# FFN down projection on the tensor engine: early first-half matmuls for two output chunks, and the regrouped loop with its semaphore counts

A Trainium2 kernel in raw Bass, reviewed for correctness before it was run.

## The reference

~~~python
import jax, jax.numpy as jnp
from jax import lax
import numpy as np
D_MODEL = 1024
BATCH = 1
SEQ = 1024
DEPTH = 2
DEC_BATCH = 8
DEC_SEQ = 1
PAST_LEN = 4096
PAGE_SIZE = 128
N_A_LAYERS = DEPTH // 2
N_B_LAYERS = DEPTH - N_A_LAYERS
HEAD_DIM = 64
A_GROUPS = ((128, 1), (512, 4), (2048, 16))
N_GROUPS = len(A_GROUPS)
A_HEADS = D_MODEL // (2 * HEAD_DIM)
B_HEADS = D_MODEL // HEAD_DIM
B_KV_HEADS = 2
B_WINDOW = 128
D_FF = 2816
CONV_W = 3
ROPE_THETA = 10000.0
EPS = 1e-6
BLOCK = 128
kernel_name = "yoco_dilated_swa_sink_convffn_step"
def rms_norm(x, g):
    xf = x.astype(jnp.float32)
    y = xf * lax.rsqrt(jnp.mean(xf * xf, axis=-1, keepdims=True) + EPS)
    return (y * g.astype(jnp.float32)).astype(x.dtype)
def rope(x, pos):
    half = HEAD_DIM // 2
    inv_freq = ROPE_THETA ** (-jnp.arange(half, dtype=jnp.float32) / half)
    ang = pos.astype(jnp.float32)[:, None] * inv_freq[None, :]
    cos = jnp.cos(ang)[:, None, :]
    sin = jnp.sin(ang)[:, None, :]
    xf = x.astype(jnp.float32)
    x1, x2 = xf[..., :half], xf[..., half:]
    return jnp.concatenate([x1 * cos - x2 * sin, x2 * cos + x1 * sin], axis=-1).astype(x.dtype)
def softmax_lse(s):
    m = jnp.max(s, axis=-1, keepdims=True)
    e = jnp.exp(s - m)
    den = jnp.sum(e, axis=-1, keepdims=True)
    return e / den, (m + jnp.log(den))[..., 0]
def banded_attention(q, k, v, max_dist):
    n, L, H, hd = q.shape
    kvh = k.shape[2]
    rep = H // kvh
    blk = min(BLOCK, L)
    nb = -(-L // blk)
    pad = nb * blk - L
    qb = jnp.pad(q, ((0, 0), (0, pad), (0, 0), (0, 0))).reshape(n, nb, blk, kvh, rep, hd)
    span = max_dist + blk
    idx = jnp.arange(nb)[:, None] * blk + jnp.arange(span)[None, :]
    kpad = ((0, 0), (max_dist, pad), (0, 0), (0, 0))
    kb = jnp.pad(k, kpad)[:, idx]
    vb = jnp.pad(v, kpad)[:, idx]
    kpos = idx - max_dist
    qpos = jnp.arange(nb)[:, None] * blk + jnp.arange(blk)[None, :]
    dist = qpos[:, :, None] - kpos[:, None, :]
    valid = (dist >= 0) & (dist <= max_dist) & (kpos[:, None, :] >= 0)
    s = jnp.einsum('nbqgrd,nbkgd->nbgrqk', qb, kb).astype(jnp.float32) * (hd ** -0.5)
    s = jnp.where(valid[None, :, None, None], s, -jnp.inf)
    p, lse = softmax_lse(s)
    o = jnp.einsum('nbgrqk,nbkgd->nbqgrd', p.astype(v.dtype), vb)
    o = o.reshape(n, nb * blk, H, hd)[:, :L]
    lse = lse.transpose(0, 1, 4, 2, 3).reshape(n, nb * blk, H)[:, :L]
    return o, lse
def dilated_attention_prompt(q, k, v, window, dil):
    n, S, H, hd = q.shape
    L = S // dil
    def split(t):
        return t.reshape(n, L, dil, H, hd).transpose(0, 2, 1, 3, 4).reshape(n * dil, L, H, hd)
    o, lse = banded_attention(split(q), split(k), split(v), window // dil)
    o = o.reshape(n, dil, L, H, hd).transpose(0, 2, 1, 3, 4).reshape(n, S, H, hd)
    lse = lse.reshape(n, dil, L, H).transpose(0, 2, 1, 3).reshape(n, S, H)
    return o, lse
def dilated_attention_sample(q, k_new, v_new, kv_cache, window, dil):
    n, T, H, hd = q.shape
    wb = kv_cache.shape[2]
    kc = jnp.concatenate([kv_cache[:, 0].astype(k_new.dtype), k_new], axis=1)
    vc = jnp.concatenate([kv_cache[:, 1].astype(v_new.dtype), v_new], axis=1)
    m = jnp.arange(window // dil + 1)
    idx = wb + jnp.arange(T)[:, None] - m[None, :] * dil
    valid = idx >= 0
    idxc = jnp.maximum(idx, 0)
    kg = kc[:, idxc]
    vg = vc[:, idxc]
    s = jnp.einsum('nthd,ntmhd->nthm', q, kg).astype(jnp.float32) * (hd ** -0.5)
    s = jnp.where(valid[None, :, None, :], s, -jnp.inf)
    p, lse = softmax_lse(s)
    o = jnp.einsum('nthm,ntmhd->nthd', p.astype(vc.dtype), vg)
    new_cache = jnp.stack([kc[:, T:], vc[:, T:]], axis=1)
    return o, lse, new_cache
def a_mixer(hn, pos, caches, w_in, q_g, k_g, w_out):
    n, T, _ = hn.shape
    qkv = (hn @ w_in).reshape(n, T, 3, N_GROUPS, A_HEADS, HEAD_DIM)
    outs, lses, rows = [], [], []
    for g, (window, dil) in enumerate(A_GROUPS):
        q = rope(rms_norm(qkv[:, :, 0, g], q_g[g]), pos)
        k = rope(rms_norm(qkv[:, :, 1, g], k_g[g]), pos)
        v = qkv[:, :, 2, g]
        if caches is None:
            o, lse = dilated_attention_prompt(q, k, v, window, dil)
            keep = min(window, T)
            new = jnp.stack([k[:, T - keep:], v[:, T - keep:]], axis=1)
        else:
            o, lse, new = dilated_attention_sample(q, k, v, caches[g], window, dil)
        outs.append(o)
        lses.append(lse)
        rows.append(new)
    wts = jax.nn.softmax(jnp.stack(lses, axis=0), axis=0)
    o = jnp.einsum('gnthd,gnth->nthd', jnp.stack(outs, axis=0), wts.astype(outs[0].dtype))
    return o.reshape(n, T, A_HEADS * HEAD_DIM) @ w_out, rows
def shared_kv(h, pos, kv_norm_g, w_kv, k_norm_g):
    n, T, _ = h.shape
    kv = (rms_norm(h, kv_norm_g) @ w_kv).reshape(n, T, 2, B_KV_HEADS, HEAD_DIM)
    k = rope(rms_norm(kv[:, :, 0], k_norm_g), pos)
    return k, kv[:, :, 1]
def b_attention_sample(q, kc, vc, pos):
    n, T, H, hd = q.shape
    K = kc.shape[1]
    kpos = PAST_LEN + T - K + jnp.arange(K)
    dist = pos[:, None] - kpos[None, :]
    valid = (dist >= 0) & (dist < B_WINDOW)
    qg = q.reshape(n, T, B_KV_HEADS, H // B_KV_HEADS, hd)
    s = jnp.einsum('ntgrd,nkgd->ntgrk', qg, kc).astype(jnp.float32) * (hd ** -0.5)
    s = jnp.where(valid[None, :, None, None, :], s, -jnp.inf)
    p, lse = softmax_lse(s)
    o = jnp.einsum('ntgrk,nkgd->ntgrd', p.astype(vc.dtype), vc)
    return o.reshape(n, T, H, hd), lse.reshape(n, T, H)
def conv_ffn(hn, conv_state, w_up, conv_w, conv_b, w_down):
    T = hn.shape[1]
    u = hn @ w_up
    uc = jnp.concatenate([conv_state.astype(u.dtype), u], axis=1)
    c = sum((conv_w[j] * uc[:, j:j + T] for j in range(CONV_W)), conv_b)
    gate, val = jnp.split(c, 2, axis=-1)
    return (jax.nn.silu(gate) * val) @ w_down, uc[:, T:]
def trunk(x, sample, a_caches, b_cache, conv_state, attn_norm_g, ffn_norm_g, a_w_in, a_q_norm_g,
          a_k_norm_g, a_w_out, b_kv_norm_g, b_w_kv, b_k_norm_g, b_w_q, b_q_norm_g, b_sinks, b_w_out,
          ffn_w_up, ffn_conv_w, ffn_conv_b, ffn_w_down):
    n, T, _ = x.shape
    pos = (PAST_LEN if sample else 0) + jnp.arange(T)
    h = x
    new_a = [[] for _ in A_GROUPS]
    new_conv = []
    k_sh = v_sh = new_b = None
    for layer in range(DEPTH):
        hn = rms_norm(h, attn_norm_g[layer])
        if layer < N_A_LAYERS:
            caches = [c[layer] for c in a_caches] if sample else None
            mix, rows = a_mixer(hn, pos, caches, a_w_in[layer], a_q_norm_g[layer],
                                a_k_norm_g[layer], a_w_out[layer])
            for g in range(N_GROUPS):
                new_a[g].append(rows[g])
        else:
            if layer == N_A_LAYERS:
                k_sh, v_sh = shared_kv(h, pos, b_kv_norm_g, b_w_kv, b_k_norm_g)
                if sample:
                    k_sh = jnp.concatenate([b_cache[:, 0].astype(k_sh.dtype), k_sh], axis=1)
                    v_sh = jnp.concatenate([b_cache[:, 1].astype(v_sh.dtype), v_sh], axis=1)
                    new_b = jnp.stack([k_sh[:, T:], v_sh[:, T:]], axis=1)
                else:
                    keep = min(B_WINDOW, T)
                    new_b = jnp.stack([k_sh[:, T - keep:], v_sh[:, T - keep:]], axis=1)
            j = layer - N_A_LAYERS
            q = (hn @ b_w_q[j]).reshape(n, T, B_HEADS, HEAD_DIM)
            q = rope(rms_norm(q, b_q_norm_g[j]), pos)
            if sample:
                o, lse = b_attention_sample(q, k_sh, v_sh, pos)
            else:
                o, lse = banded_attention(q, k_sh, v_sh, B_WINDOW - 1)
            o = o * jax.nn.sigmoid(lse - b_sinks[j].astype(jnp.float32))[..., None].astype(o.dtype)
            mix = o.reshape(n, T, B_HEADS * HEAD_DIM) @ b_w_out[j]
        h = h + mix
        cs = conv_state[layer] if sample else jnp.zeros((n, CONV_W - 1, 2 * D_FF), h.dtype)
        f, ncs = conv_ffn(rms_norm(h, ffn_norm_g[layer]), cs, ffn_w_up[layer], ffn_conv_w[layer],
                          ffn_conv_b[layer], ffn_w_down[layer])
        h = h + f
        new_conv.append(ncs)
    a_out = [jnp.stack(r, axis=0) for r in new_a]
    return h, a_out, new_b, jnp.stack(new_conv, axis=0)
def setup_inputs(seed: int = 0) -> dict:
    key = jax.random.key(seed)
    ks = iter(jax.random.split(key, 40))
    def nrm(shape, scale):
        return scale * jax.random.normal(next(ks), shape, jnp.float32)
    def gain(shape):
        return 1.0 + 0.05 * jax.random.normal(next(ks), shape, jnp.float32)
    def a_cache(window):
        return nrm((N_A_LAYERS, DEC_BATCH, 2, min(window, PAST_LEN), A_HEADS, HEAD_DIM), 1.0)
    tap_bias = (jnp.arange(CONV_W) == CONV_W - 1).astype(jnp.float32)[None, :, None]
    return {
        "x_prompt": nrm((BATCH, SEQ, D_MODEL), 1.0),
        "x_sample": nrm((DEC_BATCH, DEC_SEQ, D_MODEL), 1.0),
        "cache_a_kv_w128": a_cache(A_GROUPS[0][0]),
        "cache_a_kv_w512": a_cache(A_GROUPS[1][0]),
        "cache_a_kv_w2048": a_cache(A_GROUPS[2][0]),
        "cache_b_kv": nrm((DEC_BATCH, 2, min(B_WINDOW, PAST_LEN), B_KV_HEADS, HEAD_DIM), 1.0),
        "state_ffn_conv": nrm((DEPTH, DEC_BATCH, CONV_W - 1, 2 * D_FF), 1.0),
        "attn_norm_g": gain((DEPTH, D_MODEL)),
        "ffn_norm_g": gain((DEPTH, D_MODEL)),
        "a_w_in": nrm((N_A_LAYERS, D_MODEL, 3 * N_GROUPS * A_HEADS * HEAD_DIM), D_MODEL ** -0.5),
        "a_q_norm_g": gain((N_A_LAYERS, N_GROUPS, HEAD_DIM)),
        "a_k_norm_g": gain((N_A_LAYERS, N_GROUPS, HEAD_DIM)),
        "a_w_out": nrm((N_A_LAYERS, A_HEADS * HEAD_DIM, D_MODEL), (A_HEADS * HEAD_DIM) ** -0.5),
        "b_kv_norm_g": gain((D_MODEL,)),
        "b_w_kv": nrm((D_MODEL, 2 * B_KV_HEADS * HEAD_DIM), D_MODEL ** -0.5),
        "b_k_norm_g": gain((HEAD_DIM,)),
        "b_w_q": nrm((N_B_LAYERS, D_MODEL, B_HEADS * HEAD_DIM), D_MODEL ** -0.5),
        "b_q_norm_g": gain((N_B_LAYERS, HEAD_DIM)),
        "b_sinks": nrm((N_B_LAYERS, B_HEADS), 1.0),
        "b_w_out": nrm((N_B_LAYERS, B_HEADS * HEAD_DIM, D_MODEL), (B_HEADS * HEAD_DIM) ** -0.5),
        "ffn_w_up": nrm((DEPTH, D_MODEL, 2 * D_FF), D_MODEL ** -0.5),
        "ffn_conv_w": nrm((DEPTH, CONV_W, 2 * D_FF), 0.3) + tap_bias,
        "ffn_conv_b": nrm((DEPTH, 2 * D_FF), 0.02),
        "ffn_w_down": nrm((DEPTH, D_FF, D_MODEL), D_FF ** -0.5),
    }
def reference(x_prompt, x_sample, cache_a_kv_w128, cache_a_kv_w512, cache_a_kv_w2048, cache_b_kv,
              state_ffn_conv, attn_norm_g, ffn_norm_g, a_w_in, a_q_norm_g, a_k_norm_g, a_w_out,
              b_kv_norm_g, b_w_kv, b_k_norm_g, b_w_q, b_q_norm_g, b_sinks, b_w_out,
              ffn_w_up, ffn_conv_w, ffn_conv_b, ffn_w_down):
    weights = (attn_norm_g, ffn_norm_g, a_w_in, a_q_norm_g, a_k_norm_g, a_w_out, b_kv_norm_g,
               b_w_kv, b_k_norm_g, b_w_q, b_q_norm_g, b_sinks, b_w_out,
               ffn_w_up, ffn_conv_w, ffn_conv_b, ffn_w_down)
    y_prompt, a_p, b_p, conv_p = trunk(x_prompt, False, None, None, None, *weights)
    y_sample, a_s, b_s, conv_s = trunk(
        x_sample, True, (cache_a_kv_w128, cache_a_kv_w512, cache_a_kv_w2048),
        cache_b_kv, state_ffn_conv, *weights)
    return (y_prompt, y_sample, a_p[0], a_s[0], a_p[1], a_s[1], a_p[2], a_s[2], b_p, b_s, conv_p, conv_s)
_drawn_inputs = setup_inputs
def setup_inputs(seed=0):
    import zlib
    import numpy as np
    out = dict(_drawn_inputs(seed))
    spreads = {}
    factors = {'a_q_norm_g': 7.068, 'b_q_norm_g': 8.0, 'b_sinks': 7.785}
    for name, (base, spread) in spreads.items():
        noise = np.random.default_rng([zlib.crc32(name.encode()), seed]).standard_normal(out[name].shape)
        drawn = base * np.exp(spread * noise) if base else spread * noise
        out[name] = __import__('jax').numpy.asarray(drawn.astype(out[name].dtype))
    for name, factor in factors.items():
        out[name] = (out[name] * factor).astype(out[name].dtype)
    return out
~~~

## The kernel before

This version passed the check below.

Parts that the change does not touch are left out, as marked.

~~~python
from contextlib import ExitStack
import numpy as np
import concourse.bass as bass
from concourse import mybir
F32 = mybir.dt.float32
F32R = mybir.dt.float32r
BF16 = mybir.dt.bfloat16
ALU = mybir.AluOpType
ACT = mybir.ActivationFunctionType
AX_X = mybir.AxisListType.X
P = 128
D = 1024
KC = D // P
SEQ = 1024
NS = 8
T = SEQ + NS
NT = 3
TH = T // NT
HD = 64
DFF = 2816
FC = DFF // P
PAST = 4096
GROUPS = ((128, 1), (512, 4), (2048, 16))
NG = len(GROUPS)
A_PAIRS = 4
B_CHUNKS = 8
EPS = 1e-6
SCALE = HD ** -0.5
MASKED = -1e30
RING = 3
BODY = 6
A_CHUNKS = 36
NTILE = SEQ // P
U_QKV = RING
U_AOUT = U_QKV + A_CHUNKS
U_FFN0 = U_AOUT + 4
FFN_TURNS = FC // 2
FFN_UNITS = 6 * FFN_TURNS
U_KV = U_FFN0 + FFN_UNITS
U_BQ = U_KV + 2
U_BOUT = U_BQ + B_CHUNKS
U_FFN1 = U_BOUT + 8
U_END = U_FFN1 + FFN_UNITS
C_ID, C_ONES, C_E64, C_E128, C_BLK, C_ROT = 0, 128, 256, 264, 272, 400
C_MQ, C_MK = 528, 1040
C_COS, C_SIN = 1552, 1552 + T
C_END = C_SIN + T
CUR, PREV_A, BOTH, PREV_B = range(4)
# ... lines 49 to 94 left out
def batch_tokens(x, g, kind, blocks):
# ... lines 96 to 98 left out
    if g == 1:
        s = x.rearrange("p (n s) -> p s n", s=4)
        return s[:, 0:4, P:2 * P] if kind == PREV_A else s[:, t0 // 2:t0 // 2 + 2, :]
    return x.rearrange("p (n s) -> p s n", s=8)[:, t0:t0 + 4, :]
def build(nc, a, outs):
    with ExitStack() as ctx:
        def sb(name, shape, dt=F32):
            return ctx.enter_context(nc.sbuf_tensor(name, shape, dt))
        def sem(name):
            return ctx.enter_context(nc.semaphore(name))
# ... lines 109 to 111 left out
        w_raw = sb("w_raw", [P, RING, 1024])
        w_hi = sb("w_hi", [P, RING, 1024], F32R)
        w_lo = sb("w_lo", [P, RING, 1024], F32R)
        f_hi = sb("f_hi", [P, 2, T], F32R)
        f_lo = sb("f_lo", [P, 2, T], F32R)
        cst = sb("cst", [P, C_BLK])
        head_ops = sb("head_ops", [P, 2, P], F32R)
# ... lines 119 to 135 left out
        ARENA = 10800
        arena = sb("arena", [P, ARENA])
        acc = ctx.enter_context(nc.psum_tensor("acc", [P, 6, 512], F32))
        aux = ctx.enter_context(nc.psum_tensor("aux", [P, 2, 512], F32))
# ... lines 140 to 142 left out
        def carve(*sizes):
# ... lines 144 to 147 left out
            assert at <= ARENA, at
            return views
        scratch = nc.dram_tensor("scratch", [46, P, T], F32).ap()
        ident_in = sem("ident_in")
# ... lines 152 to 165 left out
        lo_ready = sem("lo_ready")
        w_used = sem("w_used")
        n_sq = sem("n_sq")
        n_mm = sem("n_mm")
# ... lines 170 to 186 left out
        stored = [sem(f"stored{i}") for i in range(2)]
        res_full = sem("res_full")
        h_added = sem("h_added")
        up_evac = sem("up_evac")
        conv_step = sem("conv_step")
        conv_out = sem("conv_out")
        e_ready = sem("e_ready")
        f_raw = sem("f_raw")
        fhi_ready = sem("fhi_ready")
        flo_ready = sem("flo_ready")
        d_done = sem("d_done")
        tail_turned = sem("tail_turned")
# ... lines 199 to 231 left out
        SA, SB = Attn("a"), Attn("b")
# ... lines 233 to 245 left out
        ZA, ZB = Sample("sa"), Sample("sb")
        MA, MB = Mixer(NG), Mixer(1)
        PV0 = {id(MA): 0, id(MB): 2 * len(MB.batches)}
        def unit_at(u0, m=0, i=0):
            assert m % RING == 0
            if m:
                return u0 % RING, u0 + m * i, u0 // RING + (m // RING) * i
            return u0 % RING, u0, u0 // RING
        def load(sp, src, u0, m=0, i=0):
            slot, u, _ = unit_at(u0, m, i)
# ... lines 256 to 258 left out
        def split_hi(act, u0, m=0, i=0):
            slot, u, use = unit_at(u0, m, i)
            act.wait_ge(w_landed[slot], 16 * use)
            act.wait_ge(w_used, u - RING + 1)
            act.copy(w_hi[:, slot, :], w_raw[:, slot, :]).then_inc(hi_ready, 1)
        def split_ahead(act, u0, m=0, i=0):
            if m or u0 + 2 < U_END:
                split_hi(act, u0 + 2, m, i)
        def split_lo(pool, u0, m=0, i=0):
            slot, u, _ = unit_at(u0, m, i)
            pool.wait_ge(hi_ready, u + 1)
            pool.tensor_tensor(w_lo[:, slot, :], w_raw[:, slot, :], w_hi[:, slot, :].bitcast(F32),
                               ALU.subtract).then_inc(lo_ready, 1)
        def units_pool(pool, u0, u1):
# ... lines 273 to 276 left out
            for u in range(u0 + RING * loops, u1):
                split_lo(pool, u)
        def product(pe, out, whi, wlo, ahi, alo, first, last):
            pe.matmul(out, whi, ahi, start=first, stop=False)
            pe.matmul(out, whi, alo, start=False, stop=False)
            return pe.matmul(out, wlo, ahi, start=False, stop=last)
        def normed_product(pe, slot, n):
            w1 = w_hi[:, slot, :].rearrange("p (k n) -> p k n", n=P)
            w2 = w_lo[:, slot, :].rearrange("p (k n) -> p k n", n=P)
            for j in range(KC):
                pe.wait_ge(n_lo, 8 * n + j + 1)
                for t in range(NT):
                    mm = product(pe, acc_set(0)[:, t, :], w1[:, j, :], w2[:, j, :],
                                 xh[:, j, TH * t:TH * t + TH], xl[:, j, TH * t:TH * t + TH], j == 0, j == KC - 1)
                    if j == KC - 1:
                        yield mm
        def thirds(x):
            return x.rearrange("p (t n) -> p t n", n=TH)
        def acc_set(n):
            return acc[:, 3 * (n % 2):3 * (n % 2) + 3, 0:TH]
        def wcols(w, c, width=P):
            return w.rearrange("(k p) (c n) -> p k c n", p=P, n=width)[:, :, c, :]
        w_in = a["a_w_in"].rearrange("l k n -> (l k) n")
        w_aout = a["a_w_out"].rearrange("l k n -> (l k) n")
        w_q = a["b_w_q"].rearrange("l k n -> (l k) n")
        w_bout = a["b_w_out"].rearrange("l k n -> (l k) n")
        XS = 4
# ... lines 304 to 322 left out
        def gains_sp(sp):
            gains = [a["attn_norm_g"][0], a["ffn_norm_g"][0], a["b_kv_norm_g"], a["attn_norm_g"][1],
                     a["ffn_norm_g"][1]]
            for n, g in enumerate(gains):
                sp.dma_start(norm_rows[KC * n:KC * n + KC, :], g.rearrange("(k p) -> k p", p=P)).then_inc(tab_in, 16)
            sp.wait_ge(gain_rows_set, 1)
# ... lines 329 to 351 left out
        CONSTS_IN = 16 * 4
        GAINS_IN = 16 * (5 + 8 + 1)
# ... lines 354 to 432 left out
        CONSTS_SET = 11
# ... lines 434 to 436 left out
        STAT = {0: 0, 1: 1, 2: 2, 4: 3}
# ... lines 438 to 447 left out
        def norm_act(act, n):
            if n in STAT:
                act.wait_ge(n_mm, STAT[n] + 1)
                act.activation(thirds(rinv[:]), acc_set(0), ACT.Ln, bias=eps[:], scale=1.0 / D).then_inc(n_stat, 1)
                act.wait_ge(n_stat, 2 * STAT[n] + 1)
                act.activation(rinv[:], rinv[:], ACT.Exp, scale=-0.5).then_inc(n_stat, 1)
# ... lines 454 to 456 left out
        def norm_pe(pe, n):
            pe.wait_ge(n_add, 7 * STAT[n] + 7)
            for t in range(NT):
                mm = pe.matmul(acc_set(0)[:, t, :], ones, sq_sum[:, TH * t:TH * t + TH], start=True, stop=True)
            mm.then_inc(n_mm, 1)
        def norm_dve(v, n):
# ... lines 463 to 475 left out
        CH = 2
        CH_B = CH + A_CHUNKS
        Q_B = 24
        qg, sq_p, rr, ob0, ob1, t1b, t2b, lnb = carve(T, T, T, T, T, 2 * TH, 2 * TH, 2 * TH)
        outb = [ob0, ob1]
        sq_hi, qg_hi, sq_lo, qg_lo = f_hi[:, 0, :], f_hi[:, 1, :], f_lo[:, 0, :], f_lo[:, 1, :]
        def third(x, t):
            return x[:, TH * t:TH * t + TH]
        def counts_pe(pe):
            pe.sem_inc(w_used, RING)
            pe.sem_inc(third_full, 2 * CH)
        def counts_act(act):
            act.sem_inc(hi_ready, RING)
            act.sem_inc(acc_evac, 3 * CH)
        def proj_normed(pe, c, u0, n):
            pe.wait_ge(lo_ready, u0 + 1)
            pe.wait_ge(acc_evac, 3 * c - 3)
            for t, mm in enumerate(normed_product(pe, u0 % RING, n)):
                mm.then_inc(w_used if t == NT - 1 else third_full, 1)
        def proj_main(pe, c, k, u0, m, i, t):
            slot, u, _ = unit_at(u0, m, i)
            if t == 0:
                pe.wait_ge(lo_ready, u + 1)
                pe.wait_ge(acc_evac, 3 * c - 3)
            w1 = w_hi[:, slot, :].rearrange("p (k n) -> p k n", n=P)
            w2 = w_lo[:, slot, :].rearrange("p (k n) -> p k n", n=P)
            for j in range(KC):
                mm = product(pe, acc_set(k)[:, t, :], w1[:, j, :], w2[:, j, :], third(xh[:, j, :], t),
                             third(xl[:, j, :], t), j == 0, j == KC - 1)
            mm.then_inc(w_used if t == NT - 1 else third_full, 1)
        def proj_aux(pe, c, q, t):
            for bank, m, hi, lo, n, used, ready in (
# ... lines 508 to 510 left out
                pe.wait_ge(used, 3 * q + t)
                pe.matmul(aux[:, bank, 0:TH], m, third(hi, t), start=True, stop=False)
                pe.matmul(aux[:, bank, 0:TH], m, third(lo, t), start=False, stop=True) \
                    .then_inc(ready, 1)
        def proj_evac(act, c, k, u0, m, i, t, gain):
            _, u, _ = unit_at(u0, m, i)
            if t < NT - 1:
                act.wait_ge(third_full, 2 * c + t + 1)
            else:
                act.wait_ge(w_used, u + 1)
            act.wait_ge(chunk_out, 3 * c + t - 2)
            if gain is not None:
                act.activation(third(sq_p, t), acc_set(k)[:, t, :], ACT.Square)
                act.activation(third(qg, t), acc_set(k)[:, t, :], ACT.Copy, scale=gain).then_inc(acc_evac, 1)
                act.wait_ge(acc_evac, 3 * c + t + 1)
                act.copy(third(sq_hi, t), third(sq_p, t)).then_inc(sq_split, 1)
            else:
                act.copy(third(qg, t), acc_set(k)[:, t, :]).then_inc(acc_evac, 1)
        def proj_stat(act, q, t):
            s = third(lnb, t % 2)
            act.wait_ge(ssq_ready, 3 * q + t + 1)
            act.wait_ge(r_ready, 3 * q + t)
            act.activation(s, aux[:, 0, 0:TH], ACT.Ln, bias=eps[:], scale=1.0 / HD).then_inc(ln_done, 1)
            act.wait_ge(ln_done, 3 * q + t + 1)
            act.activation(third(rr, t), s, ACT.Exp, scale=-0.5).then_inc(r_ready, 1)
        def proj_split(v, c, q, t):
            n = 3 * q + t
            v.wait_ge(acc_evac, 3 * c + t + 1)
            v.tensor_copy(third(qg_hi, t), third(qg, t)).then_inc(qg_split, 1)
            v.wait_ge(qg_split, n + 1)
            v.tensor_tensor(third(qg_lo, t), third(qg, t), third(qg_hi, t).bitcast(F32), ALU.subtract) \
                .then_inc(aux_split, 1)
            v.wait_ge(sq_split, n + 1)
            v.tensor_tensor(third(sq_lo, t), third(sq_p, t), third(sq_hi, t).bitcast(F32), ALU.subtract) \
                .then_inc(aux_split, 1)
        def proj_dve(v, c, k, q, t):
# ... lines 547 to 549 left out
            if q is None:
                v.tensor_copy(third(outb[k], t), third(qg, t)).then_inc(chunk_out, 1)
                return
            n = 3 * q + t
            s1, s2 = third(t1b, t % 2), third(t2b, t % 2)
            v.wait_ge(chunk_out, 3 * c + t)
            v.tensor_tensor(s1, third(qg, t), third(rope[:, 0, :], t), ALU.mult).then_inc(qk_step, 1)
            v.wait_ge(rot_ready, 3 * q + t + 1)
            v.tensor_tensor(s2, aux[:, 1, 0:TH], third(rope[:, 1, :], t), ALU.mult).then_inc(rot_used, 1)
            v.wait_ge(qk_step, 2 * n + 1)
            v.wait_ge(rot_used, 3 * q + t + 1)
            v.tensor_tensor(s1, s1, s2, ALU.add).then_inc(qk_step, 1)
            v.wait_ge(qk_step, 2 * n + 2)
            v.wait_ge(r_ready, 3 * q + t + 1)
            v.tensor_tensor(third(outb[k], t), s1, third(rr, t), ALU.mult).then_inc(chunk_out, 1)
        def proj_a(eng, first, main, aux_of, aux_first):
            def step(one, other):
# ... lines 567 to 569 left out
            with eng.Fori(0, 3) as i:
                for e in range(BODY):
                    for t in range(NT):
                        step(lambda: main(e + 1, BODY, i, t), lambda: aux_of(e, BODY, i, t))
            for n in range(3 * BODY + 1, A_CHUNKS):
                for t in range(NT):
                    step(lambda: main(n, 0, 0, t), lambda: aux_of(n - 1, 0, 0, t) if n <= 24 else None)
        def proj_a_pe(pe):
# ... lines 578 to 580 left out
        def proj_a_act(act):
            def main(n, m, i, t):
                if t == 0:
                    split_ahead(act, U_QKV + n, m, i)
                gain = None if m == 0 and n >= 24 else head_g[:, bass.ds(n + m * i, 1)] if m else head_g[:, n:n + 1]
                proj_evac(act, CH + n + m * i, n % 2, U_QKV + n, m, i, t, gain)
            proj_a(act, lambda: [main(0, 0, 0, t) for t in range(NT)], main, lambda n, m, i, t: proj_stat(act, n + m * i, t), True)
        def proj_a_dve(v):
            for t in range(2):
                proj_split(v, CH, 0, t)
            with v.Fori(0, 24 // BODY - 1) as i:
                for e in range(BODY):
                    for t in range(NT):
                        proj_dve(v, CH + e + BODY * i, e % 2, e + BODY * i, t)
                        f, tf = (e, 2) if t == 0 else (e + 1, t - 1)
                        proj_split(v, CH + f + BODY * i, f + BODY * i, tf)
            for n in range(24 - BODY, 24):
                for t in range(NT):
                    proj_dve(v, CH + n, n % 2, n, t)
                    f, tf = (n, 2) if t == 0 else (n + 1, t - 1)
                    if f < 24:
                        proj_split(v, CH + f, f, tf)
            with v.Fori(0, 12 // BODY) as i:
                for e in range(BODY):
                    for t in range(NT):
                        proj_dve(v, CH + 24 + e + BODY * i, e % 2, None, t)
        def store_chunk(sp, c, k, to):
# ... lines 608 to 620 left out
        def proj_b_pe(pe):
            norm_pe(pe, 2)
            proj_normed(pe, CH_B, U_KV, 2)
            for t in range(NT):
                proj_main(pe, CH_B + 1, 1, U_KV + 1, 0, 0, t)
                proj_aux(pe, CH_B, Q_B, t)
            proj_normed(pe, CH_B + 2, U_BQ, 3)
            for n in range(1, B_CHUNKS):
                for t in range(NT):
                    proj_main(pe, CH_B + 2 + n, n % 2, U_BQ + n, 0, 0, t)
                    proj_aux(pe, CH_B + 1 + n, Q_B + n, t)
            for t in range(NT):
                proj_aux(pe, CH_B + 1 + B_CHUNKS, Q_B + B_CHUNKS, t)
        def proj_b_act(act):
            split_ahead(act, U_KV)
            for t in range(NT):
                proj_evac(act, CH_B, 0, U_KV, 0, 0, t, head_g[:, 36:37])
            split_ahead(act, U_KV + 1)
            for t in range(NT):
                proj_stat(act, Q_B, t)
                proj_evac(act, CH_B + 1, 1, U_KV + 1, 0, 0, t, None)
            act.wait_ge(w_used, U_BQ)
            norm_act(act, 3)
            for n in range(B_CHUNKS):
                split_ahead(act, U_BQ + n)
                for t in range(NT):
                    if n:
                        proj_stat(act, Q_B + n, t)
                    proj_evac(act, CH_B + 2 + n, n % 2, U_BQ + n, 0, 0, t, head_g[:, 38 + n:39 + n])
            for t in range(NT):
                proj_stat(act, Q_B + B_CHUNKS, t)
        def proj_b_dve(v):
            for t in range(NT):
                proj_split(v, CH_B, Q_B, t)
            for t in range(NT):
                proj_dve(v, CH_B, 0, Q_B, t)
            for t in range(NT):
                proj_dve(v, CH_B + 1, 1, None, t)
            norm_dve(v, 3)
            for t in range(2):
                proj_split(v, CH_B + 2, Q_B + 1, t)
            for n in range(B_CHUNKS):
                for t in range(NT):
                    proj_dve(v, CH_B + 2 + n, n % 2, Q_B + 1 + n, t)
                    f, tf = (n, 2) if t == 0 else (n + 1, t - 1)
# ... lines 666 to 674 left out
        ADDED = {"a": 0, 0: KC, "b": KC + KC * FFN_TURNS, 1: 2 * KC + KC * FFN_TURNS}
        def out_main(pe, n, k, u0, half, kcs, last_of_unit):
            slot, u, _ = unit_at(u0)
            pe.wait_ge(lo_ready, u + 1)
            w1 = w_hi[:, slot, :].rearrange("p (k n) -> p k n", k=kcs)
            w2 = w_lo[:, slot, :].rearrange("p (k n) -> p k n", k=kcs)
            for t in range(NT):
                for j in range(kcs):
                    mm = product(pe, acc_set(k)[:, t, :], w1[:, j, P * half:P * half + P],
                                 w2[:, j, P * half:P * half + P], third(xh[:, j, :], t), third(xl[:, j, :], t),
                                 j == 0, j == kcs - 1)
            mm.then_inc(w_used if last_of_unit else res_full, 1)
        def add_to_h(v, n, k):
            v.tensor_tensor(thirds(hT[:, n, :]), thirds(hT[:, n, :]), acc_set(k), ALU.add).then_inc(h_added, 1)
        def aout_pe(pe):
            pe.wait_ge(ZA.fin, 1)
# ... lines 691 to 702 left out
        def aout_dve(v):
            for n in range(KC):
                if n % 2 == 0:
                    v.wait_ge(res_full, n // 2 + 1)
                else:
                    v.wait_ge(w_used, U_AOUT + n // 2 + 1)
                add_to_h(v, n, n % 2)
                if n:
# ... lines 711 to 724 left out
        def bout_dve(v):
            for n in range(KC):
                v.wait_ge(w_used, U_BOUT + n + 1)
                add_to_h(v, n, n % 2)
                if n:
# ... lines 730 to 733 left out
        GATE, VAL = 0, 1
        u_ext, c_out = [ug, uv], [cg, cv]
        UPS = 4 * FFN_TURNS
        CONV_STEPS = 4
        TURN_STEPS = 4 * CONV_STEPS
        LAST = FFN_TURNS - 1
        class Turn:
            def __init__(self, l, i, last):
                self.l, self.i, self.last = l, i, last
                self.m = 0 if last else 6
                self.off = 6 * i if last else 0
                self.ii = 0 if last else i
                self.unit0 = [U_FFN0, U_FFN1][l]
                self.up = UPS * l + 4 * i
                self.added = ADDED[l] + KC * i
                self.res = 4 + 7 * FFN_TURNS * l + 7 * i
                self.f = 2 * FFN_TURNS * l + 2 * i
                self.steps = TURN_STEPS * FFN_TURNS * l + CONV_STEPS + TURN_STEPS * i
                self.d0 = 4 if last else 5
            def unit(self, o):
                return self.unit0 + self.off + o, self.m, self.ii
            def no(self, o):
                return unit_at(*self.unit(o))[1]
        def turns(eng, l, body, *extra):
            with eng.Fori(0, LAST) as i:
                body(eng, Turn(l, i, False))
            body(eng, Turn(l, LAST, True))
        def up_pe(pe, unit, k):
            slot, u, _ = unit_at(*unit)
            pe.wait_ge(lo_ready, u + 1)
            w1 = w_hi[:, slot, :].rearrange("p (k n) -> p k n", n=P)
            w2 = w_lo[:, slot, :].rearrange("p (k n) -> p k n", n=P)
            for t in range(NT):
                for j in range(KC):
                    mm = product(pe, acc_set(k)[:, t, :], w1[:, j, :], w2[:, j, :], third(xh[:, j, :], t),
                                 third(xl[:, j, :], t), j == 0, j == KC - 1)
            mm.then_inc(w_used, 1)
        def ffn_turn_pe(pe, z):
            pe.wait_ge(h_added, z.added - 1)
            up_pe(pe, z.unit(1), 1)
            pe.wait_ge(h_added, z.added)
            pe.wait_ge(up_evac, z.up + 1)
            up_pe(pe, z.unit(2), 0)
            pe.wait_ge(up_evac, z.up + 2)
            up_pe(pe, z.unit(3), 1)
            if not z.last:
                pe.wait_ge(up_evac, z.up + 3)
                up_pe(pe, z.unit(4), 0)
            k0 = 0 if z.last else 1
            slots = [unit_at(*z.unit(z.d0 + e))[0] for e in range(2)]
            pe.wait_ge(lo_ready, z.no(z.d0 + 1) + 1)
            pe.wait_ge(flo_ready, z.f + 2)
            for n in range(KC):
                if n == 0:
                    pe.wait_ge(up_evac, z.up + (3 if z.last else 4))
                elif n == 1:
                    pe.wait_ge(up_evac, z.up + (4 if z.last else 5))
                else:
                    pe.wait_ge(h_added, z.added + n - 1)
                for t in range(NT):
                    for e, s in enumerate(slots):
                        mm = product(pe, acc_set(k0 + n)[:, t, :], w_hi[:, s, P * n:P * n + P],
                                     w_lo[:, s, P * n:P * n + P], third(f_hi[:, e, :], t),
                                     third(f_lo[:, e, :], t), e == 0, e == 1)
                        if n == KC - 1 and t == NT - 1:
                            mm.then_inc(w_used, 1)
                if n < KC - 1:
                    mm.then_inc(res_full, 1)
        def ffn_pe(pe, l):
            norm_pe(pe, 1 + 3 * l)
            u0 = [U_FFN0, U_FFN1][l]
            pe.wait_ge(lo_ready, u0 + 1)
            *_, mm = normed_product(pe, u0 % RING, 1 + 3 * l)
            mm.then_inc(w_used, 1)
            turns(pe, l, ffn_turn_pe)
            pe.wait_ge(conv_out, UPS * (l + 1))
            pe.wait_ge(tail_set, 2 * l)
            for s in range(5):
                mm = pe.transpose(aux[0:4 * FC, s // 4, P * (s % 4):P * (s % 4) + P],
                                  u_tail[:, 2 * s:2 * s + 2, :].rearrange("p a c -> p (a c)"), ident)
            mm.then_inc(tail_turned, 1)
        def up_evac_act(act, z, o, which, k):
            split_ahead(act, *z.unit(o))
            act.wait_ge(w_used, z.no(o) + 1)
            act.wait_ge(conv_out, z.up + o - 1)
            act.copy(thirds(u_ext[which][:, 2:U1]), acc_set(k)).then_inc(up_evac, 1)
        def gate_act(act, z, e):
            act.wait_ge(conv_out, z.up + 2 * e + 1)
            act.wait_ge(f_raw, z.f + e)
            act.activation(ebuf, cg, ACT.Silu).then_inc(e_ready, 1)
            act.wait_ge(f_raw, z.f + e + 1)
            act.wait_ge(w_used, z.no(1))
            act.copy(f_hi[:, e, :], fbuf).then_inc(fhi_ready, 1)
        def ffn_turn_act(act, z):
            up_evac_act(act, z, 1, VAL, 1)
            gate_act(act, z, 0)
            up_evac_act(act, z, 2, GATE, 0)
            up_evac_act(act, z, 3, VAL, 1)
            gate_act(act, z, 1)
            if not z.last:
                up_evac_act(act, z, 4, GATE, 0)
            split_ahead(act, *z.unit(z.d0))
            if z.last and z.l == 0:
                for k in range(KC):
                    square_act(act, 2, k, lambda e: e.wait_ge(h_added, ADDED["b"] - KC + k + 1))
            split_ahead(act, *z.unit(z.d0 + 1))
        def ffn_act(act, l):
            norm_act(act, 1 + 3 * l)
            act.preload_act_table_set("silu_and_others")
            u0 = [U_FFN0, U_FFN1][l]
            split_ahead(act, u0)
            act.wait_ge(w_used, u0 + 1)
            act.copy(thirds(u_ext[GATE][:, 2:U1]), acc_set(0)).then_inc(up_evac, 1)
            turns(act, l, ffn_turn_act)
            if l == 0:
                act.preload_act_table_set("natural_log_exp_and_others")
        def conv_dve(v, l, n, which, ch, s, products):
# ... lines 851 to 853 left out
            cs = c[:, SEQ:T].unsqueeze(2)
            v.wait_ge(up_evac, n + 1)
            v.wait_ge(f_raw, products)
            v.tensor_scalar(c[:, 0:T], u[:, 2:U1], w[2], w[3], ALU.mult, ALU.add).then_inc(conv_step, 1)
# ... lines 858 to 867 left out
        def gated_dve(v, z, e):
            v.wait_ge(conv_out, z.up + 2 * e + 2)
            v.wait_ge(e_ready, z.f + e + 1)
            v.wait_ge(flo_ready, z.f + e)
            v.tensor_tensor(fbuf, cv, ebuf, ALU.mult).then_inc(f_raw, 1)
            v.wait_ge(fhi_ready, z.f + e + 1)
            v.tensor_tensor(f_lo[:, e, :], fbuf, f_hi[:, e, :].bitcast(F32), ALU.subtract).then_inc(flo_ready, 1)
        def ffn_turn_dve(v, z):
            s, l, g = z.steps, z.l, 2 * z.i
            conv_dve(v, l, z.up + 1, VAL, FC + g, s, z.f)
            gated_dve(v, z, 0)
            s += CONV_STEPS
            conv_dve(v, l, z.up + 2, GATE, g + 1, s, z.f + 1)
            conv_dve(v, l, z.up + 3, VAL, FC + g + 1, s + CONV_STEPS, z.f + 1)
            gated_dve(v, z, 1)
            s += 2 * CONV_STEPS
            if not z.last:
                conv_dve(v, l, z.up + 4, GATE, g + 2, s, z.f + 2)
            k0 = 0 if z.last else 1
            for n in range(KC):
                if n < KC - 1:
                    v.wait_ge(res_full, z.res + n + 1)
                else:
                    v.wait_ge(w_used, z.no(z.d0 + 1) + 1)
                add_to_h(v, n, k0 + n)
                if z.last and l == 0 and n:
                    square_dve(v, 2, n - 1)
            if z.last and l == 0:
                square_dve(v, 2, KC - 1)
        def ffn_dve(v, l):
# ... lines 898 to 908 left out
        TAILS = 1 + NS
        up_w = [a["ffn_w_up"][l] for l in range(2)]
        def down_unit(l, c):
            return a["ffn_w_down"][l].rearrange("(c p) (k n) -> c p k n", p=P, k=1)[c]
        CACHE_PIECES = (A_PAIRS, B_CHUNKS, 2 * FFN_TURNS + 1)
        ROW = 8 * HD
# ... lines 915 to 922 left out
        def ffn_turn_sp(sp, z):
# ... lines 924 to 927 left out
            copy_piece(sp, 2, FFN_TURNS * l + z.i)
            if not z.last:
                load(sp, wcols(up_w[l], g + 2), *z.unit(4))
            for e in range(2):
# ... lines 932 to 943 left out
        EXPORTS = [(0, 7, 1), (1, 4, 4), (2, 0, 4), (2, 4, 4)]
        class Buffers:
            def __init__(self, M):
                if M.ng > 1:
                    vt, pt, self.mrow, bm, self.stg, self.o_raw = carve(
                        24 * 192, 3 * 512, SEQ, 2 * M.cols, 4 * 512, SEQ)
                    self.q = [[x[:, 4 + g, 0:SEQ].bitcast(F32) for x in (xh, xl)] for g in range(NG)]
                    self.k = [x.bitcast(F32) for x in (f_hi[:, 0, 0:SEQ], f_hi[:, 1, 0:SEQ], f_lo[:, 0, 0:SEQ])]
                    self.v = [x.bitcast(F32) for x in (xh[:, 7, 0:SEQ], xl[:, 7, 0:SEQ], f_lo[:, 1, 0:SEQ])]
                    self.padded = [self.q[g][h] for g in range(NG) for h in range(2)]
                else:
                    q0, q1, k0, k1, vt, pt, self.mrow, bm, self.o_raw, self.e_row = carve(
                        SEQ, SEQ, SEQ, SEQ, 8 * 192, 3 * 512, SEQ, 2 * M.cols, SEQ, SEQ)
                    self.q, self.k, self.v = [q0, q1], [k0, k1], [f_hi[:, 0, 0:SEQ].bitcast(F32)]
                    self.padded = self.k
                self.ng = M.ng
# ... lines 960 to 963 left out
            def queries(self, g, hh, slot):
                return self.q[g][hh] if self.ng > 1 else self.q[slot]
            def keys(self, g, hh):
                return self.k[g] if self.ng > 1 else self.k[hh]
        BUF = {id(M): Buffers(M) for M in (MA, MB)}
        def moves(M):
            vt = [("t", g, t, 4) for g in range(M.ng) for t in (0, 4)]
            if M.ng == 1:
                return vt
            return vt + [("v", *e) for e in EXPORTS] + [("k", *e) for e in EXPORTS]
        def moves_pe(pe, M, S, it, r):
            B, nb, NM = BUF[id(M)], len(M.batches), len(moves(M))
            pe.wait_ge(S.v_in, 16 * (3 if M.ng > 1 else 2) * (r + 1))
            for n, (what, g, t0, cnt) in enumerate(moves(M)):
                if n < 6:
                    pe.wait_ge(S.sc_exp, 2 * nb * it)
# ... lines 980 to 988 left out
        def moves_dve(v_, M, S, it, r):
            B, nb, NM = BUF[id(M)], len(M.batches), len(moves(M))
            for n, (what, g, t0, cnt) in enumerate(moves(M)):
                v_.wait_ge(S.moved, NM * r + n + 1)
                if what == "t":
# ... lines 994 to 1001 left out
        def attn_pe(pe, M, S, it, r, slot=0):
# ... lines 1003 to 1006 left out
            for hh in range(2):
                for b, (g, kind, blocks) in enumerate(M.batches):
                    n = nb * hh + b
                    if n < 6:
# ... lines 1011 to 1015 left out
                    pe.matmul(acc[:, n % 6, 0:w], ident_b[:],
                              masks[:, 0, kind, :].unsqueeze(1).to_broadcast([P, len(blocks), P]),
                              start=True, stop=False)
                    for e, (tq, tk, _) in enumerate(blocks):
                        mm = pe.matmul(acc[:, n % 6, P * e:P * e + P], tile_tokens(B.queries(g, hh, slot), g, tq),
                                       tile_tokens(B.keys(g, hh), g, tk), start=False, stop=e == len(blocks) - 1)
# ... lines 1022 to 1028 left out
            def scores(n):
# ... lines 1030 to 1039 left out
                pe.matmul(acc[:, n % 6, 0:w], sel[:, hh, :], batch_tokens(neg_max[:, :], g, kind, blocks),
                          start=False, stop=False)
                for e, (tq, tk, _) in enumerate(blocks):
                    mm = pe.matmul(acc[:, n % 6, P * e:P * e + P], tile_tokens(B.keys(g, hh), g, tk),
                                   tile_tokens(B.queries(g, hh, slot), g, tq), start=False,
                                   stop=e == len(blocks) - 1)
                mm.then_inc(S.sc_full, 1)
            def values(n):
# ... lines 1048 to 1054 left out
                probs = B.pt[:, 512 * (n % 3):512 * (n % 3) + 512]
                if M.ng == 1 and b == nb - 1:
                    for half in range(2):
                        pe.matmul(aux[:, half, :], sel_den[:, hh, :], B.e_row[0:2, 512 * half:512 * half + 512],
                                  start=False, stop=False, skip_group_check=True)
                for e, (tq, tk, _) in enumerate(blocks):
                    pe_ = probs[:, P * e:P * e + P]
                    kw = dict(start=b < 2 and e == 0, stop=b == nb - 1, skip_group_check=True)
                    if g < 2:
                        mm = pe.matmul(tile_tokens(o, g, tq), B.vt[:, 8 * g + tk, vc], pe_, **kw)
# ... lines 1065 to 1074 left out
        def head_rows_of(hh):
            return slice(HD * hh, HD * hh + HD), slice(HD * (1 - hh), HD * (1 - hh) + HD)
        def attn_act(act, M, S, it):
            B, nb, pv0 = BUF[id(M)], len(M.batches), PV0[id(M)]
# ... lines 1079 to 1100 left out
        def attn_pool(pool, M, S, it):
            B = BUF[id(M)]
# ... lines 1103 to 1108 left out
            pool.wait_ge(S.o_hi, it + 1)
            pool.sem_inc(S.o_go, 1)
            pool.tensor_tensor(xl[:, it, 0:SEQ], B.o, xh[:, it, 0:SEQ].bitcast(F32), ALU.subtract).then_inc(S.o_lo, 1)
        def clear_dve(v_, M, S):
            B = BUF[id(M)]
            for n, x in enumerate(B.padded):
                other = HD * (1 - n % 2)
                v_.memset(x[other:other + HD, :], 0.0)
            v_.memset(B.vt[:, :, HD:2 * HD], 1.0).then_inc(S.cleared, 1)
        def attn_dve(v_, M, S, it):
            B, nb, pv0 = BUF[id(M)], len(M.batches), PV0[id(M)]
            bm = B.bm
            for hh in range(2):
                for b, (g, kind, blocks) in enumerate(M.batches):
                    n = nb * hh + b
                    c0 = blocks[0][2]
# ... lines 1125 to 1136 left out
            NR = M.ng + (M.ng == 1)
# ... lines 1138 to 1160 left out
        def attn_a_sp(sp, i):
            B, S, M = BUF[id(MA)], SA, MA
# ... lines 1163 to 1173 left out
            for w in (1, 0):
                for s, (g, t0, cnt) in enumerate(EXPORTS):
                    sp.wait_ge(S.copied, NM * i + 10 - 4 * w + s + 1)
                    sp.sem_inc(S.seen, 1)
                    kept = min(GROUPS[g][0], SEQ)
                    first = t0 - (SEQ - kept) // P
# ... lines 1180 to 1184 left out
        PAIRS_KV = B_CHUNKS // 2
# ... lines 1186 to 1199 left out
        CROW = A_PAIRS * P
# ... lines 1201 to 1205 left out
        STEPS_A = NG * NS // 2
        def sample_a_sp(sp):
# ... lines 1208 to 1212 left out
            for n in range(2 * STEPS_A):
                w, (g, s2) = n // STEPS_A, divmod(n % STEPS_A, NS // 2)
                if 4 <= n < STEPS_A + 4:
                    sp.wait_ge(ZA.moved, 2 * (n - 4) + 2 + 6)
                elif n >= STEPS_A + 4:
                    sp.wait_ge(ZA.pe, n - STEPS_A - 3)
                src = caches[g][0, 2 * s2:2 * s2 + 2, w].rearrange("s (n d) h e -> n d s (h e)", d=GROUPS[g][1])
                sp.dma_start(s_ring[:, n % 4, :, :], src[:, 0]).then_inc(ZA.cache[n % 4], 16)
                if n == 4:
                    sp.wait_ge(ZA.kt, 6)
                    for w2 in range(2):
                        for g2 in range(NG):
                            W = GROUPS[g2][0]
# ... lines 1226 to 1228 left out
        def sample_a_pe(pe):
# ... lines 1230 to 1278 left out
            for n in range(STEPS_A):
# ... lines 1280 to 1282 left out
                for e in range(2):
                    s = 2 * s2 + e
                    for c in range(4):
                        mm = pe.matmul(acc[:, 3, 16 * c + 2 * s:16 * c + 2 * s + 2],
                                       s_ring[:, r % 4, e, P * c:P * c + P],
                                       s_pT[:, 64 * g + 8 * c + s:64 * g + 8 * c + s + 33:32],
                                       start=(n == 0 and e == 0 and c == 0), stop=False, skip_group_check=True)
                mm.then_inc(ZA.pe, 1)
            for g in range(NG):
# ... lines 1292 to 1351 left out
        NH = 2 * B_CHUNKS
# ... lines 1353 to 1357 left out
        def sample_b_sp(sp):
# ... lines 1359 to 1362 left out
            sp.dma_start(b_new.rearrange("p (c t) -> p c t", c=2),
                         scratch[A_CHUNKS:A_CHUNKS + 2, :, SEQ - P:SEQ].rearrange("c p t -> p c t")) \
                .then_inc(ZB.cols, 16)
            for w, x in enumerate((b_k, b_v)):
                sp.dma_start(x.rearrange("p (s c) -> p s c", s=NS),
                             a["cache_b_kv"][:, w].rearrange("s w h d -> w s (h d)")).then_inc(ZB.cache[w], 16)
# ... lines 1369 to 1496 left out
        COPIES = sum(CACHE_PIECES) + 1 + 2
# ... lines 1498 to 1626 left out
INPUTS = ["x_prompt", "x_sample", "cache_a_kv_w128", "cache_a_kv_w512", "cache_a_kv_w2048", "cache_b_kv",
# ... lines 1628 to 1630 left out
OUTPUTS = [
# ... lines 1632 to 1638 left out
def kernel(**inputs):
# ... lines 1640 to 1646 left out
    for name, x in arrays.items():
        a[name[3:]] = nc.dram_tensor(name, x.shape, F32, kind="ExternalInput").ap()
    for name, shape in OUTPUTS:
        outs[name] = nc.dram_tensor("out_" + name, shape, F32, kind="ExternalOutput").ap()
# ... lines 1651 to 1654 left out
~~~

## The change

Each FFN turn multiplies two gated 128-row chunks, `e = 0` and `e = 1`, by the down weights. The change lets the tensor engine start the `e = 0` half of output chunks 0 and 1 once the first gated chunk is split, instead of waiting for both. The six partial sums stay open in the six `acc` banks until the second chunk arrives. The remaining chunks run as before, and the turn still adds two to `w_used`, one for each weight slot it frees.

~~~diff
--- before.py
+++ after.py
@@ -781,25 +781,28 @@
                 up_pe(pe, z.unit(4), 0)
             k0 = 0 if z.last else 1
             slots = [unit_at(*z.unit(z.d0 + e))[0] for e in range(2)]
             pe.wait_ge(lo_ready, z.no(z.d0 + 1) + 1)
+            def down(n, e, t):
+                s = slots[e]
+                return product(pe, acc_set(k0 + n)[:, t, :], w_hi[:, s, P * n:P * n + P],
+                               w_lo[:, s, P * n:P * n + P], third(f_hi[:, e, :], t), third(f_lo[:, e, :], t),
+                               e == 0, e == 1)
+            pe.wait_ge(flo_ready, z.f + 1)
+            for n in range(2):
+                pe.wait_ge(up_evac, z.up + n + (3 if z.last else 4))
+                for t in range(NT):
+                    down(n, 0, t)
             pe.wait_ge(flo_ready, z.f + 2)
             for n in range(KC):
-                if n == 0:
-                    pe.wait_ge(up_evac, z.up + (3 if z.last else 4))
-                elif n == 1:
-                    pe.wait_ge(up_evac, z.up + (4 if z.last else 5))
-                else:
+                if n >= 2:
                     pe.wait_ge(h_added, z.added + n - 1)
                 for t in range(NT):
-                    for e, s in enumerate(slots):
-                        mm = product(pe, acc_set(k0 + n)[:, t, :], w_hi[:, s, P * n:P * n + P],
-                                     w_lo[:, s, P * n:P * n + P], third(f_hi[:, e, :], t),
-                                     third(f_lo[:, e, :], t), e == 0, e == 1)
-                        if n == KC - 1 and t == NT - 1:
-                            mm.then_inc(w_used, 1)
-                if n < KC - 1:
-                    mm.then_inc(res_full, 1)
+                    if n >= 2:
+                        down(n, 0, t)
+                    mm = down(n, 1, t)
+                mm.then_inc(res_full if n < KC - 1 else w_used, 1)
+            pe.sem_inc(w_used, 1)
         def ffn_pe(pe, l):
             norm_pe(pe, 1 + 3 * l)
             u0 = [U_FFN0, U_FFN1][l]
             pe.wait_ge(lo_ready, u0 + 1)
~~~

## The check

The check is the build for the chip, then a run in the instruction-level simulator with its race detector on. The run must end, and the outputs must be finite and agree with the reference within bounds. The ways it can end:

A. it passes
B. a data race: two accesses to the same memory (SBUF, PSUM or DRAM) that nothing orders, a PSUM bank conflict among them
C. a semaphore race: a wait that different increments can meet, or an increment or clear that is not ordered with a wait and can change what the wait sees
D. deadlock or hang: instructions wait on each other for ever, whether the build finds the cycle, the simulator stops, or the run times out
E. NaN or inf turns up in an output or on the way
F. wrong values: finite, but they differ from the reference by more than the check allows
G. a read of memory that was never written or still holds another tile's data, or an access out of bounds
H. the build refuses the kernel: no space, an operand or instruction that the hardware rules do not allow, or a check of the builder such as low-precision accumulation
I. the chip stops the program with an error

## The review, before the run

**PSUM banks.** `acc_set(k0 + n)` for n = 0 and 1 covers banks 0-2 and 3-5, one bank per third `t`. The early pass opens six groups in six different banks. By the Trainium skill's PSUM page, a starting matmul clears the written-bits of its own bank only, so no group clears another. `down(n, 1, t)` continues with `start=False` and closes the group. `normed_product` already keeps three groups open in three banks, so this should be accepted. Order within each bank is unchanged: three matmuls of `e = 0`, then three of `e = 1`. Numerics are identical.

**Reuse of `acc`.**
- Not last, `k0 = 1`: n = 0 uses set 1, last filled by unit 3, whose evacuation makes `up_evac` z.up+4. n = 1 uses set 0, filled by unit 4, evacuated at z.up+5. The new wait `z.up + n + 4` gives exactly 4 and 5.
- Last, `k0 = 0`: units 2 and 3 give z.up+3 and z.up+4, which also match.
- For n >= 2, `h_added >= z.added + n - 1` says chunk n-2 has been added to `hT`. This is unchanged.

**Operands.** `flo_ready >= z.f + 1` follows `f_lo[:, 0]`, and the vector engine waited on `fhi_ready` before writing it, so both halves of chunk 0 are ready. `lo_ready >= z.no(z.d0 + 1) + 1` still precedes all the down matmuls and covers both weight slots.

**Deadlock.** The early wait for z.up+5 needs `up_evac_act(..., 4, ...)`, which sits behind `gate_act(act, z, 1)`. That gate needs `conv_out`, `f_raw` and an older `w_used`, none of which comes from this turn's down matmuls. No cycle found.

**Counts.** `res_full` gets 7 per turn. `w_used` gets 1 from the last matmul and 1 from `pe.sem_inc(w_used, 1)`, so the totals agree with the old version over every trip.
- `v.wait_ge(w_used, z.no(z.d0 + 1) + 1)` needs both increments. So does the next turn's `act.wait_ge(w_used, z.no(1))`.
- The last PSUM read and the rewriting of `f_hi` are therefore safe.

**The intermediate value of `w_used`: least trust.** Take a non-last turn with down units 5 and 6.
- Before the tail, `w_used` is no(4)+1 = no(5). The two increments take it to no(6), then no(6)+1.
- ACT runs `split_ahead(act, *z.unit(z.d0 + 1))`, which splits unit 8 into the slot of unit 5. It waits `w_used >= u - RING + 1` = no(8)-2 = no(6). One increment is enough.
- Before, the first increment hung on the final `e = 0` matmul, so no(6) meant that slot 0 had been read.
- Now one increment belongs to the final matmul and the other to a bare semaphore instruction behind it. The PSUM page of the Trainium skill warns that such an instruction waits only for dispatch of earlier work, not for its completion.
- At n = 7 the sequencer passes the `h_added` wait, dispatches 18 matmuls (3 thirds x 2 chunks x 3) and can then run `sem_inc`. Nine of those matmuls read slot 0 (`w_hi` in six, `w_lo` in three).
- Either increment can therefore take `w_used` to no(6). If the bare one is first, ACT's `act.copy(w_hi[:, slot, :], ...)` overwrites slot 0 while matmuls still read it. Pool's `w_lo` write follows through `hi_ready`.
- No wait on the tensor engine stands between the last matmul and `sem_inc`. The `sem_inc` in `counts_pe` is harmless because it precedes the work.

This repeats in every non-last turn. The detector may name the ambiguous wait (C) or the overwrite of `w_hi` (B). It passes only if the simulator orders a bare increment after earlier matmuls of the same engine.

Chances: A 0.33, B 0.19, C 0.40, D 0.02, E 0.01, F 0.02, G 0.01, H 0.02, I 0.00.

Forecast: C

## The result

The version failed with a semaphore race.

~~~text
SemaphoreRace: Activation (I-2096) waits for semaphore $121 w_used >= 49, which can be met by PE (I-10106) (incremented it to 49) and also by PE (I-10107) (incremented it to 50): on hardware the wait may pass after either.
~~~

## The repair

A later version passed the same check. Against the failing version:

~~~diff
--- before.py
+++ after.py
@@ -792,22 +792,25 @@
                 pe.wait_ge(up_evac, z.up + n + (3 if z.last else 4))
                 for t in range(NT):
                     down(n, 0, t)
             pe.wait_ge(flo_ready, z.f + 2)
             for n in range(KC):
                 if n >= 2:
                     pe.wait_ge(h_added, z.added + n - 1)
                 for t in range(NT):
                     if n >= 2:
-                        down(n, 0, t)
-                    mm = down(n, 1, t)
-                mm.then_inc(res_full if n < KC - 1 else w_used, 1)
-            pe.sem_inc(w_used, 1)
+                        m0 = down(n, 0, t)
+                    m1 = down(n, 1, t)
+                if n < KC - 1:
+                    m1.then_inc(res_full, 1)
+                else:
+                    m0.then_inc(w_used, 1)
+                    m1.then_inc(w_used, 1)
         def ffn_pe(pe, l):
             norm_pe(pe, 1 + 3 * l)
             u0 = [U_FFN0, U_FFN1][l]
             pe.wait_ge(lo_ready, u0 + 1)
             *_, mm = normed_product(pe, u0 % RING, 1 + 3 * l)
             mm.then_inc(w_used, 1)
             turns(pe, l, ffn_turn_pe)
             pe.wait_ge(conv_out, UPS * (l + 1))
             pe.wait_ge(tail_set, 2 * l)
~~~

## Why

**The fault.** It lies in how the turn's two increments of `w_used` were regrouped. Before the change, the loop over `e` ran `mm.then_inc(w_used, 1)` under `if n == KC - 1 and t == NT - 1`. The first increment sat on the last matmul of the `e = 0` product and the second on the last of the `e = 1` product. The failing version has `mm.then_inc(res_full if n < KC - 1 else w_used, 1)`, which for the last chunk puts one increment on the final matmul. `pe.sem_inc(w_used, 1)` then follows as a separate semaphore instruction. The total is the same, but nothing orders the bare increment after the final matmul completes.

**The number 49.**
- `U_FFN0` is 3 + 36 + 4 = 43. In trip 0 of layer 0 the turn's units 1 to 6 are 44 to 49.
- `w_used` starts at `RING` and gains one per unit, so after unit 47, the last up projection of that turn, it is 48. The turn's two increments take it to 49 and 50.
- On ACT, `split_ahead(act, *z.unit(z.d0 + 1))` starts from unit 49 and splits unit 51. `act.wait_ge(w_used, u - RING + 1)` there is 51 - 3 + 1 = 49.
- The neighbouring ACT waits are for other values: unit 48 splits ahead to 50 and waits for 48, and the next turn's first unit waits for 50.

The message's `w_used >= 49` is therefore this wait in trip 0. I-10106 and I-10107 fit the final matmul and the `sem_inc` behind it. That matching is inferred from code order, since the message does not name the instructions by source line.

The wait needs one increment and there are two unordered candidates. If the matmul's arrives first, its product was the last to run and the `w_hi` slot of unit 48 (48 % 3 = 0) has been read. If the bare one arrives first, matmuls of chunk 7 may still be reading that slot, while ACT's copy for unit 51 (51 % 3 = 0) is allowed to overwrite it.

The same shape recurs in later trips. In trip 1 of layer 0 the split is for unit 57 and the wait is for 55, with the increments going to 55 and 56. The message printed names one wait alone, so those are counted, not observed.

**The repair.** Dropping `pe.sem_inc(w_used, 1)` and writing `m0.then_inc(w_used, 1)` and `m1.then_inc(w_used, 1)` removes the fault. `m0` is the last matmul of `down(7, 0, 2)`, the final reader of the first weight slot. `m1` is the last of `down(7, 1, 2)`, the final reader of the second. By the Trainium skill's page on PSUM, matmuls complete in program order, so 49 can only mean that `m0` is done and 50 that both are. That matches exactly what each waiter needs: the ACT split overwrites only the first slot. It is a cure and not a silencing, because the value now follows the completion of the reads.

The `if n < KC - 1` branch only keeps `res_full` on `m1` as before. The early pass over chunks 0 and 1, with its `flo_ready` and `up_evac` waits, is untouched by the repair and is not part of the fault.

**Not settled.** Whether the overwrite of `w_hi` would have been seen as a data race in that run, or how wide the window is, is not shown.

## On a chip

It can do harm on a chip. As the review notes, sequencer-only instructions wait for dispatch, not completion, of earlier matmuls, so ACT could overwrite `w_hi` while matmuls of the last chunk still read it, giving wrong down sums without an error. How often that would happen is not shown.

## The review in hindsight

The forecast was right and named the mechanism. The step that decided it was working the intermediate value and not only the total: "Either increment can therefore take `w_used` to no(6)." It set the ACT wait for unit 8 at no(6), which in trip 0 is 49, the value in the message. It also noticed what the old placement had meant: "the first increment hung on the final `e = 0` matmul, so no(6) meant that slot 0 had been read."

The remaining doubt was whether the simulator orders a bare increment after earlier matmuls of the same engine. The review left 0.33 on a pass for that; the tool message indicates that the race detector does not. The choice between the ambiguous wait and the overwrite of `w_hi` was weighed rather than derived, and the semaphore check spoke first.

## What to carry to other kernels

When increments of a shared semaphore are regrouped, matching totals are not enough: for each wait that needs only part of them, ask which instruction can bring that value and what it proves. A bare semaphore increment behind a matmul, with no covering wait or drain between them, does not show that the matmul is done, so it and the matmul's own increment can meet the same wait in either order. Check that each increment hangs on an instruction whose completion shows that every read of the buffer it frees is over.
